# A change to a kernel

A Trainium2 kernel in raw Bass. Each change is traced through the code before it is run; then its result is given, and at the end why.

## The inputs

From the reference program:

~~~python
D_MODEL = 1024
BATCH = 1
SEQ = 256
DEPTH = 4
CTX_LEN = 256
GRID_W = 64
N_MIXERS = 3
EPS = 1e-6
NA_HEADS = 16
NA_HEAD_DIM = D_MODEL // NA_HEADS
NA_KH = 8
NA_KW = 16
NA_SCALE = NA_HEAD_DIM ** -0.5
RET_HEADS = 4
RET_QK_DIM = D_MODEL // RET_HEADS
RET_V_DIM = 2 * D_MODEL // RET_HEADS
RET_CHUNK = 128
ROPE_BASE = 10000.0
CONV_WIDTH = 31
FFN_HIDDEN = 2816
FFN_CONV_WIDTH = 3
N_NA_LAYERS = (DEPTH + 2) // 3
N_RET_LAYERS = (DEPTH + 1) // 3
N_CONV_LAYERS = DEPTH // 3
kernel_name = 'hybrid_na_retnet_conformer_dit'
F32 = jnp.float32
_drawn_inputs = setup_inputs
def setup_inputs(seed: int = 0) -> dict:
    key = jax.random.key(seed)
    ks = iter(jax.random.split(key, 48))
    D = D_MODEL
    def nrm(shape, scale):
        return jax.random.normal(next(ks), shape, F32) * scale
    base_logit = jnp.log(jnp.power(2.0, 5.0 + jnp.arange(RET_HEADS, dtype=F32)) - 1.0)
    return {
        'x': nrm((BATCH, SEQ, D), 1.0),
        'c': nrm((BATCH, D), 1.0),
        'ctx': nrm((BATCH, CTX_LEN, D), 1.0),
        'c_ctx': nrm((D,), 1.0),
        'ada_w': nrm((DEPTH, D, 6 * D), D ** -0.5),
        'ada_b': nrm((DEPTH, 6 * D), 0.02),
        'norm_mix': 1.0 + nrm((DEPTH, D), 0.1),
        'norm_ffn': 1.0 + nrm((DEPTH, D), 0.1),
        'na_w_qkv': nrm((N_NA_LAYERS, D, 3 * D), D ** -0.5),
        'na_w_o': nrm((N_NA_LAYERS, D, D), D ** -0.5),
        'na_q_gain': 1.0 + nrm((N_NA_LAYERS, NA_HEAD_DIM), 0.1),
        'na_k_gain': 1.0 + nrm((N_NA_LAYERS, NA_HEAD_DIM), 0.1),
        'na_rpb': nrm((N_NA_LAYERS, NA_HEADS, 2 * NA_KH - 1, 2 * NA_KW - 1), 0.1),
        'ret_w_q': nrm((N_RET_LAYERS, D, RET_HEADS * RET_QK_DIM), D ** -0.5),
        'ret_w_k': nrm((N_RET_LAYERS, D, RET_HEADS * RET_QK_DIM), D ** -0.5),
        'ret_w_v': nrm((N_RET_LAYERS, D, RET_HEADS * RET_V_DIM), D ** -0.5),
        'ret_w_g': nrm((N_RET_LAYERS, D, RET_HEADS * RET_V_DIM), D ** -0.5),
        'ret_w_o': nrm((N_RET_LAYERS, RET_HEADS * RET_V_DIM, D), (RET_HEADS * RET_V_DIM) ** -0.5),
        'ret_gn_gain': 1.0 + nrm((N_RET_LAYERS, RET_HEADS * RET_V_DIM), 0.1),
        'ret_decay_logit': base_logit + nrm((N_RET_LAYERS, 2, RET_HEADS), 0.1),
        'cv_w_pw1': nrm((N_CONV_LAYERS, D, 2 * D), D ** -0.5),
        'cv_b_pw1': nrm((N_CONV_LAYERS, 2 * D), 0.02),
        'cv_w_dw': nrm((N_CONV_LAYERS, CONV_WIDTH, D), CONV_WIDTH ** -0.5),
        'cv_b_dw': nrm((N_CONV_LAYERS, D), 0.02),
        'cv_ln_g': 1.0 + nrm((N_CONV_LAYERS, D), 0.1),
        'cv_ln_b': nrm((N_CONV_LAYERS, D), 0.02),
        'cv_w_pw2': nrm((N_CONV_LAYERS, D, D), D ** -0.5),
        'cv_b_pw2': nrm((N_CONV_LAYERS, D), 0.02),
        'ffn_w_up': nrm((DEPTH, D, 2 * FFN_HIDDEN), D ** -0.5),
        'ffn_w_dw': nrm((DEPTH, FFN_CONV_WIDTH, FFN_HIDDEN), FFN_CONV_WIDTH ** -0.5),
        'ffn_b_dw': nrm((DEPTH, FFN_HIDDEN), 0.02),
        'ffn_w_down': nrm((DEPTH, FFN_HIDDEN, D), FFN_HIDDEN ** -0.5),
    }
def setup_inputs(seed=0):
    import zlib
    import numpy as np
    out = dict(_drawn_inputs(seed))
    spreads = {}
    factors = {'na_q_gain': 4.091,
     'na_k_gain': 4.361,
     'na_rpb': 8.0,
     'cv_b_pw1': 8.0,
     'cv_b_dw': 8.0,
     'cv_ln_b': 8.0,
     'cv_b_pw2': 6.909,
     'ffn_b_dw': 3.375}
    for name, (base, spread) in spreads.items():
        noise = np.random.default_rng([zlib.crc32(name.encode()), seed]).standard_normal(out[name].shape)
        drawn = base * np.exp(spread * noise) if base else spread * noise
        out[name] = __import__('jax').numpy.asarray(drawn.astype(out[name].dtype))
    for name, factor in factors.items():
        out[name] = (out[name] * factor).astype(out[name].dtype)
    return out
~~~

## The kernel

This version passes the check below. Parts that the changes do not touch are left out, as marked.

~~~python
from contextlib import ExitStack
import numpy as np
import concourse.bass as bass
from concourse import mybir
F32 = mybir.dt.float32
F32R = mybir.dt.float32r
ALU = mybir.AluOpType
ACT = mybir.ActivationFunctionType
AX = mybir.AxisListType.X
P = 128
D = 1024
C = D // P
CTX = 256
SEQ = 256
T = CTX + SEQ
TB = T // P
DEPTH = 4
GRID_W = 64
EPS = 1e-6
ALL = slice(0, T)
# ... lines 21 to 23 left out
NA_HD = D // NA_HEADS
NA_KH = 8
NA_KW = 16
RPB_H = 2 * NA_KH - 1
RPB_W = 2 * NA_KW - 1
ROWS = SEQ // GRID_W
RET_HEADS = 4
RET_QK = D // RET_HEADS
RET_V = 2 * D // RET_HEADS
# ... lines 33 to 39 stand in the diff
SLOTS = 4
LEAD = 3
GROUP = 8 * P
ADA_SLICES = 6 * D // 512
ADA_FIRST = 4
QUAD = P // 4
V_BANKS = (6, 7, 0, 1), (2, 3, 4, 5)
FAR = 1e30
class Step:
    def __init__(self, first, per=0, i=0):
        self.first, self.per, self.i = first, per, i
        self.slot = first % SLOTS
        self.n = first + per * i
        self.lap = first // SLOTS + (per // SLOTS) * i
    def ahead(self, k):
        return Step(self.first + k, self.per, self.i)
# ... lines 56 to 59 left out
        p = {"mix": group, "mix_tile": tile, "mix_ready": ready}
# ... lines 61 to 88 left out
def bodies(engine, count, unroll=False):
    if unroll:
        yield from range(count)
    else:
        with engine.Fori(0, count) as i:
            yield i
def peeled(engine, count):
    yield 0, True
    if count > 1:
        with engine.Fori(1, count) as i:
            yield i, False
def build(nc, x, ada, weights, ada_in, ada_bias, gain, na_gain, rpb, na_mask, rope, decay, dist, gn_gain,
# ... lines 101 to 103 left out
    with ctx:
        def sb(name, shape, dt=F32):
            return ctx.enter_context(nc.sbuf_tensor(name, shape, dt))
        def sem(name):
            return ctx.enter_context(nc.semaphore(name))
        X = sb("X", [P, C, T])
        Hhi = sb("Hhi", [P, C, T], F32R)
        with nc.sbuf_tensor("O", [P, C, TB, P], F32) as O:
            pass
        Hlo = sb("Hlo", [P, C, T], F32R)
# ... lines 114 to 117 left out
        hb = sb("hb", [P, 2, T])
        total = sb("total", [P, T])
        square = sb("square", [P, 2, T])
        root = sb("root", [P, T])
        last_square = root
        diagonal = root
        token_root = sb("token_root", [P, 2 * TB])
        rows = sb("rows", [P, 512])
        mod = sb("mod", [P, 2, 6 * C, 2])
        scale = sb("scale", [P, 2, C, 2])
# ... lines 128 to 138 left out
        cvb = sb("cvb", [P, 6, C])
        cvf = sb("cvf", [P, C, CONV_W])
        fff = sb("fff", [P, DEPTH, FC, 4])
        one = sb("one", [P, P])
        one_head = sb("one_head", [P, P])
        ident = sb("ident", [P, P])
        picker = sb("picker", [P, 2])
        eps = sb("eps", [P, 1])
# ... lines 147 to 152 left out
        def region(*tensors):
            with ExitStack() as stack:
                return [stack.enter_context(nc.sbuf_tensor(n, s, dt)) for n, s, dt in tensors]
# ... lines 156 to 158 left out
        Ghi, Glo = region(("Ghi", [P, FC, T], F32R), ("Glo", [P, FC, T], F32R))
        _, ada_ring = region(("ring_skip", [P, RING], F32), ("ada_ring", [P, 4, GROUP], F32))
        QK, V, rel, prob, probT, Qz = region(
            ("QK", [P, 2 * C, T], F32), ("V", [P, TB, D], F32), ("rel", [P, NA_HEADS, 6, GRID_W], F32),
            ("prob", [P, 2, T], F32), ("probT", [P, 2, T], F32), ("Qz", [P, 2, T], F32))
        _, rel_in = region(("na_qk", [P, 2 * C * T], F32), ("rel_in", [P, NA_HEADS // 2 * 6, GRID_W], F32))
        _, na_sq, na_root = region(("na_skip", [P, 2 * C * T + TB * D + NA_HEADS * 6 * GRID_W], F32),
                                   ("na_sq", [P, 2, T], F32), ("na_root", [P, 4, T], F32))
        QKr, Vr, On, decay_t = region(
            ("QKr", [P, 2 * C, T], F32), ("Vr", [P, TB, 2 * D], F32), ("On", [P, TB, 2 * D], F32),
            ("decay_t", [P, 2, DIST_W], F32))
        OT, = region(("OT", [P, RET_VC, T], F32))
        Yhi, Ylo = region(("Yhi", [P, RET_VC, T], F32R), ("Ylo", [P, RET_VC, T], F32R))
# ... lines 172 to 180 stand in the diff
        ada_used = sem("ada_used")
        raw_loaded = [sem(f"raw_loaded{s}") for s in range(SLOTS)]
        first_loaded = sem("first_loaded")
        const_loaded = sem("const_loaded")
        x_loaded = sem("x_loaded")
        hi_split = sem("hi_split")
        lo_split = sem("lo_split")
        weights_used = sem("weights_used")
        tile_free = sem("tile_free")
# ... lines 190 to 198 left out
        norm_summed = sem("norm_summed")
# ... lines 200 to 215 left out
        scored = sem("scored")
        biased = sem("biased")
        peaked = sem("peaked")
        exped = sem("exped")
        p_turned = sem("p_turned")
        p_copied = sem("p_copied")
        attended = sem("attended")
        inverted = sem("inverted")
        o_stored = sem("o_stored")
        o_turned = sem("o_turned")
        rope_step = sem("rope_step")
# ... lines 227 to 234 left out
        gn_rstd = sem("gn_rstd")
        gn_done = sem("gn_done")
        gn_turned = sem("gn_turned")
        ot_copied = sem("ot_copied")
        gate_silu = sem("gate_silu")
# ... lines 240 to 252 stand in the diff
        ln_silu = sem("ln_silu")
        cv_y = sem("cv_y")
        ffn_tap = sem("ffn_tap")
        gelu_done = sem("gelu_done")
        g_hi = sem("g_hi")
        g_ready = sem("g_ready")
        out_stored = sem("out_stored")
# ... lines 260 to 270 stand in the diff
            p = layers[r // 2]
            return p["up_tile"] if r % 2 else p["mix_tile"]
        def token_blocks(tok):
            return (2, 3) if tok == XT else (0, 1, 2, 3)
        def halves(tok):
            return ((1, XT),) if tok == XT else ((0, CT), (1, XT))
        FIRST_CONSTS = [(ada_bias, bias_ada), (pick, picker), (ones, one), (identity, ident)]
        CONSTS = [(gain, gains), (na_gain, qk_gain), (na_mask, mask),
                  (rope, cos_sin), (decay, logit), (gn_gain, gn), (cv_bias, cvb), (cv_filter, cvf),
# ... lines 280 to 283 left out
        def _(sp):
            for src, dst in FIRST_CONSTS:
                full = dst[tuple(slice(None) for _ in dst.shape)]
                sp.dma_start(full, src).then_inc(first_loaded, 16)
# ... lines 288 to 296 left out
            def refill(first, laps, ada_after=(), ada_first=0):
                with sp.Fori(0, laps) as i:
                    for s in range(SLOTS):
                        sp.wait_ge(weights_used, first + s + 1 + SLOTS * i)
# ... lines 301 to 322 left out
            last = layers[-1]
# ... lines 324 to 327 left out
        def _(pool):
# ... lines 329 to 345 left out
            def pairs_staged(layer):
# ... lines 347 to 351 left out
                for half in range(2):
                    if half:
                        pool.wait_ge(rel_ready, 2 * j + 1)
                    for par in range(2):
                        for a in range(6):
                            at = (j * NA_HEADS + some * half) * RPB_H * RPB_W + (a + 5 - par) * RPB_W - 48
                            src = bass.AP(rpb.tensor, at, [[1, GRID_W], [RPB_H * RPB_W, some], [1, GRID_W]])
                            dst = rel_in[:, :, :].rearrange("p (h a) k -> p h a k", a=6)
# ... lines 360 to 367 left out
                pool.wait_ge(tile_free, FREE0 + layers[layer]["mix_tile"] + 2 * C)
# ... lines 369 to 372 left out
                for i in bodies(pool, C):
                    for par in range(2):
                        pool.wait_ge(scored, SCORED0 + u0 - n_units + n_units // 2 * (par + 1) + n_units * i)
# ... lines 376 to 379 left out
            g.memset(eps[:, :], EPS).then_inc(c_ready, 1)
# ... lines 381 to 384 left out
            for layer, p in enumerate(layers):
# ... lines 386 to 388 left out
                    out_tile = p["mix_tile"] + 24
                elif layer % 3 == 1:
                    def add(dst, a0, b0):
                        return g.tensor_tensor(dst, decay_t[:, 0, a0:a0 + CTX], decay_t[:, 1, b0:b0 + CTX], ALU.add)
                    for h in range(RET_HEADS):
                        if h:
                            pool.wait_ge(mask_made, 6 * h)
                        else:
                            pool.wait_ge(rope_step, 17)
                        g.dma_start(decay_t[:, :, :], dist).then_inc(dist_loaded, 16)
                        pool.wait_ge(decayed, 2 * h + 2)
                        for b, (left, right) in enumerate((((P, 3 * P), (3 * P, P)), ((0, 2 * P), (2 * P, 0)),
                                                           ((P, 3 * P), (0, 2 * P)))):
                            if h:
                                pool.wait_ge(ret_out, 3 * (h - 1) + b + 1)
                            add(A[b][:, CT], *left).then_inc(mask_made, 1)
                            add(A[b][:, XT], *right).then_inc(mask_made, 1)
# ... lines 406 to 428 stand in the diff
                    after_residual(r + 2, p["down_tile"], ALL)
        @block.tensor
        def _(pe):
            t = nc.tensor
            def three(dst, st, w, hi, lo, start, stop):
                t.matmul(dst, Whi[:, st.slot, w], hi, start=start, stop=False)
                t.matmul(dst, Whi[:, st.slot, w], lo, start=False, stop=False)
                return t.matmul(dst, Wlo[:, st.slot, w], hi, start=False, stop=stop)
# ... lines 437 to 440 left out
            def tile(index, static, groups, hi, lo, tok, ready=None):
                pe.wait_ge(tile_free, index + 1)
                dst, k, count = bank[static % 4], 0, sum(n for _, n in groups)
                for st, n in groups:
                    pe.wait_ge(lo_split, st.n + 1)
                    for q in range(n):
                        if ready:
                            pe.wait_ge(ready[0], ready[1] + k + 1)
                        last = three(dst[:, tok], st, slice(P * q, P * q + P), hi[:, k, tok], lo[:, k, tok],
                                     k == 0, k == count - 1)
                        k += 1
                    last.then_inc(weights_used, 1)
            def two_tiles(index, steps, tok, ready, counts=(1, 1)):
                pe.wait_ge(tile_free, index + 2)
                pe.wait_ge(lo_split, steps[1].n + 1)
                for k in range(C):
                    pe.wait_ge(h_ready, ready + k + 1)
                    for m in range(2):
                        last = three(bank[m][:, tok], steps[m], slice(P * k, P * k + P), Hhi[:, k, tok],
                                     Hlo[:, k, tok], k == 0, k == C - 1)
                        if k == C - 1 and counts[m]:
                            last.then_inc(weights_used, counts[m])
# ... lines 463 to 465 left out
            def ada_slice(first, per=0, i=0):
                for k in range(C):
                    if k % 2 == 0:
                        pe.wait_ge(ada_loaded[k // 2], 16 * (first - ADA_FIRST + 1) + 16 * per * i)
                    last = ada_product(bank[6], k, ada_ring[:, k // 2, 512 * (k % 2):512 * (k % 2) + 512])
                last.then_inc(ada_used, 1)
            def ada_cols(index):
                pe.wait_ge(rows_copied, index + 1)
                for q in range(4):
                    last = t.matmul(bank[7][:, 2 * q:2 * q + 2], rows[:, P * q:P * q + P], picker[:, :],
                                    start=True, stop=True)
                last.then_inc(cols_made, 1)
            def norm_sum(r, tok):
# ... lines 479 to 483 left out
                for b in token_blocks(tok):
                    last = t.matmul(bank[4][:, 2 * b:2 * b + 2], last_square[:, P * b:P * b + P], one[:, 0:2],
# ... lines 486 to 522 left out
                            two_tiles(p["mix_tile"], steps[:2], tok, p["mix_ready"])
# ... lines 524 to 526 left out
                                tile(p["mix_tile"] + k, m, [(steps[m], C)], Hhi, Hlo, tok)
# ... lines 528 to 569 left out
                            pe.wait_ge(tile_free, FREE0 + p["mix_tile"] + 2 * C + TB)
                        if first and s == 2:
                            pe.wait_ge(tile_free, FREE0 + p["mix_tile"] + 2 * C + 2 * TB)
# ... lines 573 to 600 left out
                        tile(p["mix_tile"] + 24 + m + 4 * i, m, [(Step(p["o"] + m, 4, i), C)], Hhi, Hlo, tok)
# ... lines 602 to 606 left out
            def retention(p):
                for i, first in peeled(pe, 4):
                    if first:
                        two_tiles(p["mix_tile"], [Step(p["mix"] + m) for m in range(2)], ALL, p["mix_ready"])
                    for m in range(2 if first else 0, 4):
                        tile(p["mix_tile"] + m + 4 * i, m, [(Step(p["mix"] + m, 4, i), C)], Hhi, Hlo, ALL)
                tokens_major(p["v"], 4, p["mix_tile"] + 16)
                pe.wait_ge(tile_free, FREE0 + p["mix_tile"] + 32)
                pe.wait_ge(rope_step, 17)
                def scores(h):
                    if h:
                        pe.wait_ge(weighted, 3 * h)
                    for kb in range(TB):
                        dst = bank[kb][:, :] if kb < 2 else bank[2][:, CTX * (kb - 2):CTX * (kb - 1)]
                        for d in range(2):
                            last = t.matmul(dst, QKr[:, C + 2 * h + d, P * kb:P * kb + P],
                                            QKr[:, 2 * h + d, ALL if kb < 2 else XT], start=d == 0, stop=d == 1)
                    last.then_inc(ret_scored, 1)
                def mix_values(h):
                    for kb in range(TB):
                        pe.wait_ge(weighted, 3 * h + min(kb, 2) + 1)
                        for b in range(0 if kb < 2 else 2, TB):
                            if h and kb == 0:
                                pe.wait_ge(gn_done, TB * (h - 1) + b + 1)
                            a = A[kb][:, P * b:P * b + P] if kb < 2 else \
                                A[2][:, CTX * (kb - 2) + P * (b - 2):CTX * (kb - 2) + P * (b - 1)]
                            last = t.matmul(bank[4 + b][:, :], a, Vr[:, kb, RET_V * h:RET_V * (h + 1)],
                                            start=kb == 0, stop=kb == (1 if b < 2 else 3))
                        if kb != 2:
                            last.then_inc(ret_out, 1)
# ... lines 637 to 642 left out
                    tile(p["mix_tile"] + 32 + m, m, [(Step(p["g"] + m), C)], Hhi, Hlo, ALL)
                pe.wait_ge(gn_done, TB * RET_HEADS)
                for c in range(RET_VC):
                    if c >= 4:
                        pe.wait_ge(ot_copied, c - 3)
                    for b in range(TB):
                        last = t.transpose(bank[4 + c % 4][:, P * b:P * b + P], On[:, b, P * c:P * c + P], ident[:, :])
                    last.then_inc(gn_turned, 1)
                for i, first in peeled(pe, 4):
                    for m in range(2 if first else 0, 4):
                        tile(p["mix_tile"] + 32 + m + 4 * i, m, [(Step(p["g"] + m, 4, i), C)], Hhi, Hlo, ALL)
                pe.wait_ge(tile_free, FREE0 + p["mix_tile"] + 48)
                for i in bodies(pe, 2):
                    for m in range(4):
# ... lines 657 to 678 stand in the diff
                    for m in range(2 if first else 0, 4):
                        tile(p["mix_tile"] + 16 + m + 4 * i, m, [(Step(p["o"] + m, 4, i), C)], Hhi, Hlo, ALL)
            def ffn(layer, p):
                last_layer = layer == DEPTH - 1
                tok = XT if last_layer else ALL
                r = 2 * layer + 1
                norm_sum(r, tok)
                norm_spread(r, tok)
                for i, first in peeled(pe, FC // 2):
                    steps = [Step(p["up"] + m, 4, i) for m in range(4)]
# ... lines 689 to 708 left out
            for s in range(ADA_FIRST):
                if s >= 2:
                    pe.wait_ge(rows_copied, s - 1)
                for k in range(C):
                    if k % 2 == 0:
                        pe.wait_ge(first_ada[4 * s + k // 2], 16)
                    last = ada_product(bank[5 + s % 2], k,
# ... lines 716 to 738 left out
        def _(act):
# ... lines 740 to 743 left out
            def split(st):
                st = st.ahead(LEAD)
                if not isinstance(st.n, int) or st.n < n_groups:
                    split_group(st)
# ... lines 748 to 771 left out
            def na(layer, p):
# ... lines 773 to 813 left out
                def pair(i, first):
# ... lines 815 to 833 left out
            def retention(p):
# ... lines 835 to 837 left out
                a.activation(small[:, 2, :], small[:, 1, :], ACT.Ln, bias=1.0).then_inc(lg_step, 1)
# ... lines 839 to 845 left out
                def decays(h):
                    act.wait_ge(dist_loaded, 16 * (h + 1))
                    for way in range(2):
                        lg = log_gamma[:, RET_HEADS * way + h:RET_HEADS * way + h + 1]
                        a.activation(decay_t[:, way, :], decay_t[:, way, :], ACT.Exp, scale=lg).then_inc(decayed, 1)
                decays(0)
                for h in range(RET_HEADS):
# ... lines 853 to 855 left out
                    act.wait_ge(gn_stat, 2 * TB * (h + 1))
                    a.activation(sd4[:, :], mv[:, :, 1], ACT.Sqrt, bias=eps[:, :]).then_inc(gn_root, 1)
                for c in range(RET_VC):
                    act.wait_ge(gn_turned, c + 1)
                    a.activation(OT[:, c, :], bank[4 + c % 4][:, :], ACT.Copy).then_inc(ot_copied, 1)
                a.preload_act_table(ACT.Silu)
                for i in bodies(act, 4):
                    for m in range(4):
                        st = Step(p["g"] + m, 4, i)
                        act.wait_ge(weights_used, st.n + 1)
                        a.activation(ring[m], bank[m][:, :], ACT.Silu).then_inc(gate_silu, 1)
                        split(st)
                        act.wait_ge(y_made, m + 1 + 4 * i)
                        a.activation(Yhi[:, m + 4 * i, :], ring[m], ACT.Copy).then_inc(y_hi, 1)
                a.preload_act_table(ACT.Sqrt)
                for i in bodies(act, 2):
# ... lines 872 to 896 stand in the diff
                    if c >= 2:
# ... lines 898 to 904 stand in the diff
                    a.activation(hb[:, c % 2, :], hb[:, c % 2, :], ACT.Silu, bias=cvb[:, 4, c:c + 1],
                                 scale=cvb[:, 3, c:c + 1]).then_inc(ln_silu, 1)
                    act.wait_ge(ln_silu, c + 1)
                    a.activation(Hhi[:, c, :], hb[:, c % 2, :], ACT.Copy).then_inc(h_hi, 1)
                a.preload_act_table(ACT.Sqrt)
                for i in bodies(act, 2):
                    for m in range(4):
                        split(Step(p["o"] + m, 4, i))
            def ffn(layer, p):
# ... lines 914 to 916 left out
                for i in bodies(act, FC // 2):
                    for m in range(4):
                        split(Step(p["up"] + m, 4, i))
                        k = m // 2
                        act.wait_ge(tile_free, FREE0 + p["up_tile"] + m + 1 + 4 * i)
                        if m % 2 == 0:
                            a.activation(cv[:, k, tok], cv[:, k, tok], ACT.Gelu_apprx_tanh).then_inc(gelu_done, 1)
                        else:
                            a.activation(Ghi[:, k + 2 * i, tok], cv[:, k, tok], ACT.Copy).then_inc(g_hi, 1)
# ... lines 926 to 953 left out
        def _(dve):
# ... lines 955 to 959 left out
            def split(st):
                st = st.ahead(LEAD)
                if not isinstance(st.n, int) or st.n < n_groups:
                    split_group(st)
# ... lines 964 to 1122 left out
            def retention(p):
# ... lines 1124 to 1132 left out
                for i in bodies(dve, 4):
                    for k in range(2):
# ... lines 1135 to 1146 left out
                        dve.wait_ge(tile_free, FREE0 + p["mix_tile"] + 2 * k + 2 + 4 * i)
                        v.tensor_tensor(QKr[:, j, XT], rope_t[:, 0, :], rope_t[:, 2, :], ALU.subtract)\
                            .then_inc(rope_step, 1)
                        v.tensor_tensor(QKr[:, j + 1, XT], rope_t[:, 1, :], rope_t[:, 3, :], ALU.add)\
                            .then_inc(rope_step, 1)
                        split(st)
                tokens_major(p["v"], 4, Vr)
                def weighted_scores(h):
                    dve.wait_ge(ret_scored, h + 1)
                    for b in range(3):
                        dve.wait_ge(mask_made, 6 * h + 2 * b + 2)
                        v.scalar_tensor_tensor(A[b], bank[b][:, :], RET_QK ** -0.5, A[b],
                                               ALU.mult, ALU.mult).then_inc(weighted, 1)
                weighted_scores(0)
                for h in range(RET_HEADS):
# ... lines 1162 to 1166 left out
                    dve.wait_ge(gn_stat, 2 * TB * h + TB)
# ... lines 1168 to 1170 left out
                    v.reciprocal(sd4[:, :], sd4[:, :]).then_inc(gn_rstd, 1)
                    dve.wait_ge(gn_rstd, h + 1)
                    for b in range(TB):
                        v.tensor_scalar(On[:, b, RET_V * h:RET_V * (h + 1)], bank[4 + b][:, :], mv[:, b, 0:1],
                                        sd4[:, b:b + 1], ALU.subtract, ALU.mult).then_inc(gn_done, 1)
                for i in bodies(dve, 4):
                    for m in range(4):
                        dve.wait_ge(gate_silu, m + 1 + 4 * i)
                        v.scalar_tensor_tensor(ring[m], OT[:, m + 4 * i, :], gn[:, bass.ds(m + 4 * i, 1)],
                                               ring[m], ALU.mult, ALU.mult).then_inc(y_made, 1)
                        dve.wait_ge(y_made, m + 1 + 4 * i)
                        split(Step(p["g"] + m, 4, i))
                        dve.wait_ge(y_hi, m + 1 + 4 * i)
                        v.tensor_tensor(Ylo[:, m + 4 * i, :], ring[m], Yhi[:, m + 4 * i, :].bitcast(F32),
# ... lines 1185 to 1235 stand in the diff
                        .then_inc(h_ready, 1)
# ... lines 1237 to 1243 stand in the diff
                for i in bodies(dve, 2):
                    for m in range(4):
                        st = Step(p["o"] + m, 4, i)
                        c = m + 4 * i
                        dve.wait_ge(weights_used, st.n + 1)
                        dve.wait_ge(tile_free, FREE0 + p["mix_tile"] + 16 + c - 1)
                        v.tensor_scalar(glu_s[:, m % 2, :], bank[m][:, :], cvb[:, 5, bass.ds(c, 1)], None, ALU.add)\
# ... lines 1251 to 1254 left out
            def ffn(layer, p):
# ... lines 1256 to 1258 left out
                for i in bodies(dve, FC // 2):
                    for m in range(4):
# ... lines 1261 to 1266 left out
                        dve.wait_ge(weights_used, st.n + 1)
                        if m % 2 == 0:
                            u3 = bank[m][:, :].rearrange("p (s n) -> p s n", s=2)[:, s0:2, :]
                            c3 = cv[:, k, :].rearrange("p (s n) -> p s n", s=2)[:, s0:2, :]
                            f = fff[:, layer, bass.ds(j, 1), :]
                            dve.wait_ge(g_ready, FC * layer + k + 1 + 2 * i)
                            v.tensor_scalar(c3, u3, f[:, 0, 1:2], f[:, 0, 3:4], ALU.mult, ALU.add).then_inc(ffn_tap, 1)
                            dve.wait_ge(ffn_tap, 2 * FC * layer + 2 * k + 1 + 4 * i)
                            v.scalar_tensor_tensor(c3[:, :, 1:], u3[:, :, :-1], f[:, 0, 0:1], c3[:, :, 1:],
                                                   ALU.mult, ALU.add).then_inc(ffn_tap, 1)
                            dve.wait_ge(ffn_tap, 2 * FC * layer + 2 * k + 2 + 4 * i)
                            v.scalar_tensor_tensor(c3[:, :, :-1], u3[:, :, 1:], f[:, 0, 2:3], c3[:, :, :-1],
                                                   ALU.mult, ALU.add).then_inc(tile_free, 1)
                            split(st)
                        else:
                            dve.wait_ge(gelu_done, FC * layer + k + 1 + 2 * i)
                            v.tensor_tensor(cv[:, k, tok], cv[:, k, tok], bank[m][:, tok], ALU.mult)\
                                .then_inc(tile_free, 1)
                            split(st)
                            dve.wait_ge(g_hi, FC * layer + k + 1 + 2 * i)
                            v.tensor_tensor(Glo[:, j, tok], cv[:, k, tok], Ghi[:, j, tok].bitcast(F32), ALU.subtract)\
# ... lines 1288 to 1295 stand in the diff
                dve.wait_ge(ada_rows_made, s + 1)
                v.tensor_copy(rows[:, :], bank[5 + s % 2][:, :]).then_inc(rows_copied, 1)
                ada_store(s, 0, s)
                if s == 2:
                    invert_root(0, ALL)
            dve.wait_ge(const_loaded, CONSTS_IN)
            v.tensor_scalar(qk_gain[:, :, 0:1], qk_gain[:, :, 0:1], NA_HD ** -0.5, None, ALU.mult)
# ... lines 1303 to 1346 left out
def _constants():
    col = np.arange(GRID_W)
    start = np.clip(col - NA_KW // 2, 0, GRID_W - NA_KW)
    inside = (col[None, :] >= start[:, None]) & (col[None, :] < start[:, None] + NA_KW)
# ... lines 1351 to 1400 left out
~~~

## The check

Each version is built for the chip and then run in the instruction-level simulator with its race detector on. The run must end, and the outputs must be finite and agree with the reference within bounds. A version can fail by a data race, a semaphore race, a deadlock, NaN or inf, wrong values, a read of memory that it has not written, or a refusal by the build. The simulator fills memory that was never written with NaN and refuses most reads of bytes that still belong to an earlier tile.

## Change 1, to the kernel above

~~~diff
--- before.py
+++ after.py
@@ -33,7 +33,8 @@
 RET_VC = 2 * D // P
 DIST_W = 5 * P
 CONV_W = 31
-POOL_TAPS = 12
+PE_TAPS = 12
+CONV_PAD = CONV_W // 2
 FFN_H = 2816
 FC = FFN_H // P
 DOWN = (8, 8, 6)
@@ -172,9 +173,11 @@
         _, rope_t = region(("ret_skip", [P, 2 * C * T + 2 * TB * 2 * D], F32), ("rope_t", [P, 4, SEQ], F32))
         A = [hb[:, 0, :], square[:, 0, :], square[:, 1, :]]
         ring = [hb[:, 0, :], hb[:, 1, :], square[:, 0, :], square[:, 1, :]]
-        U, odd, pooled, prods, Wc, glu_s, zeros, rstd = region(
-            ("U", [P, 2, T], F32), ("odd", [P, 2, T], F32), ("pooled", [P, 2, T], F32), ("prods", [P, 4, T], F32),
-            ("Wc", [P, C, T], F32), ("glu_s", [P, 2, T], F32), ("zeros", [P, T], F32), ("rstd", [P, T], F32))
+        U, Uhi, Ulo, odd, Wc, glu_s, Dhi, Dlo, w_hi, w_lo, one_d = region(
+            ("U", [P, 2, 2, CTX + 2 * CONV_PAD], F32), ("Uhi", [P, 2, 2, CTX + 2 * CONV_PAD], F32R),
+            ("Ulo", [P, 2, 2, CTX + 2 * CONV_PAD], F32R), ("odd", [P, 2, T], F32), ("Wc", [P, C, T], F32),
+            ("glu_s", [P, 2, T], F32), ("Dhi", [P, 2, PE_TAPS, P], F32R), ("Dlo", [P, 2, PE_TAPS, P], F32R),
+            ("w_hi", [P, C, PE_TAPS], F32R), ("w_lo", [P, C, PE_TAPS], F32R), ("one_d", [P, P], F32))
         bank = [ctx.enter_context(nc.psum_tensor(f"bank{b}", [P, 512], F32)) for b in range(8)]
         first_ada = [sem(f"first_ada{s}") for s in range(16)]
         ada_loaded = [sem(f"ada_loaded{s}") for s in range(4)]
@@ -240,13 +243,20 @@
         y_made = sem("y_made")
         y_hi = sem("y_hi")
         glu_sigmoid = sem("glu_sigmoid")
+        pads_cleared = sem("pads_cleared")
+        filter_split = sem("filter_split")
+        diag_made = sem("diag_made")
+        u_hi = sem("u_hi")
+        u_lo = sem("u_lo")
         tap_done = sem("tap_done")
-        tap_made = sem("tap_made")
-        tap_cleared = sem("tap_cleared")
-        tap_pooled = sem("tap_pooled")
+        taps_summed = sem("taps_summed")
+        conv_done = sem("conv_done")
         ln_used = sem("ln_used")
         ln_stat = sem("ln_stat")
-        ln_mean = sem("ln_mean")
+        ln_root = sem("ln_root")
+        ln_rstd = sem("ln_rstd")
+        ln_diagonal = sem("ln_diagonal")
+        ln_spread = sem("ln_spread")
         ln_centred = sem("ln_centred")
         ln_square = sem("ln_square")
         ln_scaled = sem("ln_scaled")
@@ -260,11 +270,10 @@
         FREE0 = 4
         SCORED0 = 8
         mid = CONV_W // 2
-        order = [mid] + [k for k in range(CONV_W) if k != mid]
-        taps, pool_taps = order[:CONV_W - POOL_TAPS], order[CONV_W - POOL_TAPS:]
-        TAP_STEPS = len(taps) + 2
+        pe_first = mid - PE_TAPS // 2
+        pe_taps = list(range(pe_first, pe_first + PE_TAPS))
+        taps = [k for k in range(CONV_W) if k not in pe_taps]
         SUM_STEPS = 1 + 2 * (C - 1)
-        TAP_FREE = TAP_STEPS + 1
         def norm_tokens(layer, part):
             return XT if layer == DEPTH - 1 and part == 1 else ALL
         def residual_end(r):
@@ -406,23 +415,9 @@
                     out_tile = p["mix_tile"] + 48
                 else:
                     pool.wait_ge(norm_summed, r + 1)
-                    g.memset(zeros[:, :], 0.0).then_inc(tap_cleared, 1)
-                    pool.wait_ge(tap_cleared, 1)
-                    for i in bodies(pool, 4):
-                        for k in range(2):
-                            c = 2 * i + k
-                            pool.wait_ge(tap_done, TAP_STEPS * (c - 1) + TAP_FREE)
-                            g.tensor_tensor(pooled[:, k, :], zeros[:, :], zeros[:, :], ALU.add).then_inc(tap_cleared, 1)
-                            pool.wait_ge(tap_cleared, c + 2)
-                            for n, tap in enumerate(pool_taps):
-                                shift = tap - mid
-                                lo, hi = max(0, -shift), min(CTX, CTX - shift)
-                                place = (POOL_TAPS * k + n) % 4
-                                acc = pooled[:, k, :].rearrange("p (s n) -> p s n", s=2)[:, :, lo:hi]
-                                made = prods[:, place, :].rearrange("p (s n) -> p s n", s=2)[:, :, lo:hi]
-                                pool.wait_ge(tap_made, POOL_TAPS * c + n + 1)
-                                pool.wait_ge(tap_pooled, 4 + POOL_TAPS * c + n)
-                                g.tensor_tensor(acc, acc, made, ALU.add).then_inc(tap_pooled, 1)
+                    for t in (U, Uhi, Ulo):
+                        g.memset(t[:, :, :, 0:CONV_PAD].bitcast(F32), 0.0).then_inc(pads_cleared, 1)
+                        g.memset(t[:, :, :, CTX + CONV_PAD:].bitcast(F32), 0.0).then_inc(pads_cleared, 1)
                     out_tile = p["mix_tile"] + 16
                 after_residual(r + 1, out_tile, norm_tokens(layer, 1))
                 if layer < DEPTH - 1:
@@ -657,22 +652,48 @@
                         tile(p["mix_tile"] + 48 + m + 4 * i, m,
                              [(Step(p["o"] + 2 * m, 8, i), 8), (Step(p["o"] + 2 * m + 1, 8, i), 8)], Yhi, Ylo, ALL)
             def conv(p):
-                for i, first in peeled(pe, 4):
-                    for k in range(2):
-                        steps = [Step(p["mix"] + 2 * k + m, 4, i) for m in range(2)]
-                        if first and k == 0:
-                            two_tiles(p["mix_tile"], steps, ALL, p["mix_ready"])
-                        else:
-                            for m in range(2):
-                                tile(p["mix_tile"] + 2 * k + m + 4 * i, 2 * k + m, [(steps[m], C)], Hhi, Hlo, ALL)
+                def gated(c):
+                    steps = [Step(p["mix"] + 2 * c + m) for m in range(2)]
+                    if c == 0:
+                        two_tiles(p["mix_tile"], steps, ALL, p["mix_ready"])
+                    else:
+                        for m in range(2):
+                            tile(p["mix_tile"] + 2 * c + m, 2 * c + m, [(steps[m], C)], Hhi, Hlo, ALL)
+                def taps_of(c):
+                    k = c % 2
+                    pe.wait_ge(diag_made, c + 1)
+                    pe.wait_ge(u_lo, c + 1)
+                    if c >= 2:
+                        pe.wait_ge(taps_summed, c - 1)
+                    for n, tap in enumerate(pe_taps):
+                        window = slice(tap, tap + CTX)
+                        hi, lo = Uhi[:, k, :, window], Ulo[:, k, :, window]
+                        dst = bank[6 + k][:, :].rearrange("p (s n) -> p s n", s=2)
+                        t.matmul(dst, Dhi[:, k, n, :], hi, start=n == 0, stop=False)
+                        t.matmul(dst, Dhi[:, k, n, :], lo, start=False, stop=False)
+                        last = t.matmul(dst, Dlo[:, k, n, :], hi, start=False, stop=n == PE_TAPS - 1)
+                    last.then_inc(conv_done, 1)
+                def mean_of(c):
+                    pe.wait_ge(taps_summed, c + 1)
+                    last = t.matmul(bank[4][:, :], one_d[:, :], Wc[:, c, :], start=c == 0, stop=c == C - 1)
+                    if c == C - 1:
+                        last.then_inc(ln_stat, 1)
+                gated(0)
                 for c in range(C):
-                    pe.wait_ge(tap_done, TAP_FREE + TAP_STEPS * (c + 1))
-                    last = t.matmul(bank[4][:, :], one[:, :], Wc[:, c, :], start=c == 0, stop=c == C - 1)
-                last.then_inc(ln_stat, 1)
+                    if c + 1 < C:
+                        gated(c + 1)
+                    taps_of(c)
+                    if c:
+                        mean_of(c - 1)
+                mean_of(C - 1)
                 for c in range(C):
                     pe.wait_ge(ln_square, c + 1)
-                    t.matmul(bank[5][:, :], one[:, :], square[:, c % 2, :], start=c == 0, stop=c == C - 1)\
-                        .then_inc(ln_used, 1)
+                    for b in range(TB):
+                        last = t.matmul(bank[5][:, 2 * b:2 * b + 2], square[:, c % 2, P * b:P * b + P], one[:, 0:2],
+                                        start=c == 0 and b == 0, stop=c == C - 1 and b == TB - 1)
+                    last.then_inc(ln_used, 1)
+                pe.wait_ge(ln_diagonal, 1)
+                t.matmul(bank[4][:, :], one[:, :], diagonal[:, :], start=True, stop=True).then_inc(ln_spread, 1)
                 for i, first in peeled(pe, 2):
                     if first:
                         two_tiles(p["mix_tile"] + 16, [Step(p["o"] + m) for m in range(2)], ALL, p["o_ready"])
@@ -872,25 +893,36 @@
                     for m in range(8):
                         split(Step(p["o"] + m, 8, i))
             def conv(p):
+                def diagonals(c):
+                    if c >= 2:
+                        act.wait_ge(conv_done, c - 1)
+                    for n in range(PE_TAPS):
+                        a.activation(Dhi[:, c % 2, n, :], ident[:, :], ACT.Identity,
+                                     scale=w_hi[:, c, n:n + 1].bitcast(F32))
+                        last = a.activation(Dlo[:, c % 2, n, :], ident[:, :], ACT.Identity,
+                                            scale=w_lo[:, c, n:n + 1].bitcast(F32))
+                    last.then_inc(diag_made, 1)
                 a.preload_act_table(ACT.Sigmoid)
-                for i in bodies(act, 4):
-                    for k in range(2):
-                        c = 2 * i + k
-                        steps = [Step(p["mix"] + 2 * k + m, 4, i) for m in range(2)]
-                        act.wait_ge(weights_used, steps[1].n + 1)
-                        a.activation(glu_s[:, k, :], bank[2 * k + 1][:, :], ACT.Sigmoid,
-                                     bias=cvb[:, 1, bass.ds(c, 1)]).then_inc(glu_sigmoid, 1)
-                        act.wait_ge(tile_free, FREE0 + p["mix_tile"] + 2 * k + 1 + 4 * i)
-                        for n, tap in enumerate(pool_taps):
-                            shift = tap - mid
-                            lo, hi = max(0, -shift), min(CTX, CTX - shift)
-                            place = (POOL_TAPS * k + n) % 4
-                            act.wait_ge(tap_pooled, POOL_TAPS * c + n + 1)
-                            a.activation(prods[:, place, :].rearrange("p (s n) -> p s n", s=2)[:, :, lo:hi],
-                                         U[:, k, :].rearrange("p (s n) -> p s n", s=2)[:, :, lo + shift:hi + shift],
-                                         ACT.Identity, scale=cvf[:, bass.ds(c, 1), tap]).then_inc(tap_made, 1)
-                            if n in (4, 7):
-                                split(steps[0 if n == 4 else 1])
+                a.activation(w_hi[:, :, :], cvf[:, :, pe_first:pe_first + PE_TAPS], ACT.Copy).then_inc(filter_split, 1)
+                act.wait_ge(filter_split, 2)
+                diagonals(0)
+                for c in range(C):
+                    k = c % 2
+                    steps = [Step(p["mix"] + 2 * c + m) for m in range(2)]
+                    act.wait_ge(weights_used, steps[1].n + 1)
+                    a.activation(glu_s[:, k, :], bank[2 * k + 1][:, :], ACT.Sigmoid,
+                                 bias=cvb[:, 1, c:c + 1]).then_inc(glu_sigmoid, 1)
+                    act.wait_ge(tile_free, FREE0 + p["mix_tile"] + 2 * c + 1)
+                    if c == 0:
+                        act.wait_ge(pads_cleared, 6)
+                    if c >= 2:
+                        act.wait_ge(conv_done, c - 1)
+                    a.activation(Uhi[:, k, :, CONV_PAD:CONV_PAD + CTX], U[:, k, :, CONV_PAD:CONV_PAD + CTX],
+                                 ACT.Copy).then_inc(u_hi, 1)
+                    for m in range(2):
+                        split(steps[m])
+                    if c + 1 < C:
+                        diagonals(c + 1)
                 a.preload_act_table(ACT.Sqrt)
                 for c in range(C):
                     act.wait_ge(ln_centred, c + 1)
@@ -898,7 +930,8 @@
                         act.wait_ge(ln_used, c - 1)
                     a.activation(square[:, c % 2, :], Wc[:, c, :], ACT.Square).then_inc(ln_square, 1)
                 act.wait_ge(ln_used, C)
-                a.activation(root[:, :], bank[5][:, :], ACT.Sqrt, bias=eps[:, :], scale=1.0 / D).then_inc(ln_mean, 1)
+                a.activation(token_root[:, :], bank[5][:, 0:2 * TB], ACT.Sqrt, bias=eps[:, :], scale=1.0 / D)\
+                    .then_inc(ln_root, 1)
                 a.preload_act_table(ACT.Silu)
                 for c in range(C):
                     act.wait_ge(ln_scaled, c + 1)
@@ -1185,51 +1218,62 @@
                                         ALU.subtract).then_inc(tile_free, 1)
                 projected(1, p["o"], 2, 8, ALL)
             def conv(p):
-                u3 = U[:, :, :].rearrange("p k (s n) -> p k s n", s=2)
                 w4 = Wc[:, :, :].rearrange("p c (s n) -> p c s n", s=2)
                 z4 = odd[:, :, :].rearrange("p k (s n) -> p k s n", s=2)
-                for i in bodies(dve, 4):
-                    for k in range(2):
-                        c = 2 * i + k
-                        steps = [Step(p["mix"] + 2 * k + m, 4, i) for m in range(2)]
-                        dve.wait_ge(glu_sigmoid, c + 1)
-                        v.scalar_tensor_tensor(U[:, k, :], bank[2 * k][:, :], cvb[:, 0, bass.ds(c, 1)], glu_s[:, k, :],
-                                               ALU.add, ALU.mult).then_inc(tile_free, 1)
-                        dve.wait_ge(tile_free, FREE0 + p["mix_tile"] + 2 * k + 1 + 4 * i)
-                        dve.sem_inc(tile_free, 1)
-                        done = TAP_FREE + TAP_STEPS * c
-                        for n, tap in enumerate(taps):
-                            w = cvf[:, bass.ds(c, 1), tap]
+                inside = slice(CONV_PAD, CONV_PAD + CTX)
+                def add_pe_taps(c):
+                    dve.wait_ge(conv_done, c + 1)
+                    dve.wait_ge(tap_done, (len(taps) + 1) * (c + 1))
+                    v.scalar_tensor_tensor(Wc[:, c, :], bank[6 + c % 2][:, :], cvb[:, 2, c:c + 1], odd[:, c % 2, :],
+                                           ALU.add, ALU.add).then_inc(taps_summed, 1)
+                v.tensor_scalar(one_d[:, :], one[:, :], 1.0 / D, None, ALU.mult)
+                dve.wait_ge(filter_split, 1)
+                v.tensor_tensor(w_lo[:, :, :], cvf[:, :, pe_first:pe_first + PE_TAPS], w_hi[:, :, :].bitcast(F32),
+                                ALU.subtract).then_inc(filter_split, 1)
+                dve.wait_ge(pads_cleared, 6)
+                for c in range(C):
+                    k = c % 2
+                    steps = [Step(p["mix"] + 2 * c + m) for m in range(2)]
+                    dve.wait_ge(glu_sigmoid, c + 1)
+                    pair = glu_s[:, k, :].rearrange("p (s n) -> p s n", s=2)
+                    v.scalar_tensor_tensor(U[:, k, :, inside], bank[2 * k][:, :].rearrange("p (s n) -> p s n", s=2),
+                                           cvb[:, 0, c:c + 1], pair, ALU.add, ALU.mult).then_inc(tile_free, 1)
+                    dve.wait_ge(tile_free, FREE0 + p["mix_tile"] + 2 * c + 1)
+                    dve.sem_inc(tile_free, 1)
+                    done = (len(taps) + 1) * c
+                    for n, tap in enumerate(taps):
+                        w = cvf[:, c, tap:tap + 1]
+                        acc = w4[:, c, :, :] if n % 2 == 0 else z4[:, k, :, :]
+                        if n < 2:
+                            v.tensor_scalar(acc, U[:, k, :, tap:tap + CTX], w, None, ALU.mult).then_inc(tap_done, 1)
+                        else:
                             shift = tap - mid
                             lo, hi = max(0, -shift), min(CTX, CTX - shift)
-                            acc = w4[:, c, :, :] if n % 2 == 0 else z4[:, k, :, :]
-                            src = u3[:, k, :, lo + shift:hi + shift]
-                            if n == 0:
-                                v.tensor_scalar(acc, src, w, cvb[:, 2, bass.ds(c, 1)], ALU.mult, ALU.add)\
-                                    .then_inc(tap_done, 1)
-                            elif n == 1:
-                                v.memset(z4[:, k, :, 0:lo], 0.0)
-                                v.tensor_scalar(acc[:, :, lo:hi], src, w, None, ALU.mult).then_inc(tap_done, 1)
-                            else:
-                                dve.wait_ge(tap_done, done + n - 1)
-                                v.scalar_tensor_tensor(acc[:, :, lo:hi], src, w, acc[:, :, lo:hi], ALU.mult, ALU.add)\
-                                    .then_inc(tap_done, 1)
-                            if n in (5, 8):
-                                split(steps[0 if n == 5 else 1])
-                        dve.wait_ge(tap_done, done + len(taps))
-                        v.tensor_tensor(Wc[:, c, :], Wc[:, c, :], odd[:, k, :], ALU.add).then_inc(tap_done, 1)
-                        dve.wait_ge(tap_pooled, 4 + POOL_TAPS * (c + 1))
-                        dve.wait_ge(tap_done, done + len(taps) + 1)
-                        v.tensor_tensor(Wc[:, c, :], Wc[:, c, :], pooled[:, k, :], ALU.add).then_inc(tap_done, 1)
+                            dve.wait_ge(tap_done, done + n - 1)
+                            v.scalar_tensor_tensor(acc[:, :, lo:hi], U[:, k, :, lo + tap:hi + tap], w, acc[:, :, lo:hi],
+                                                   ALU.mult, ALU.add).then_inc(tap_done, 1)
+                        if n == 1:
+                            dve.wait_ge(u_hi, c + 1)
+                            v.tensor_tensor(Ulo[:, k, :, inside], U[:, k, :, inside],
+                                            Uhi[:, k, :, inside].bitcast(F32), ALU.subtract).then_inc(u_lo, 1)
+                        if n in (3, 8):
+                            split(steps[0 if n == 3 else 1])
+                        if n == 14 and c:
+                            add_pe_taps(c - 1)
+                    dve.wait_ge(tap_done, done + len(taps))
+                    v.tensor_tensor(odd[:, k, :], odd[:, k, :], Wc[:, c, :], ALU.add).then_inc(tap_done, 1)
+                add_pe_taps(C - 1)
                 dve.wait_ge(ln_stat, 1)
-                v.tensor_scalar(rstd[:, :], bank[4][:, :], 1.0 / D, None, ALU.mult).then_inc(ln_mean, 1)
-                dve.wait_ge(ln_mean, 1)
                 for c in range(C):
-                    v.tensor_tensor(Wc[:, c, :], Wc[:, c, :], rstd[:, :], ALU.subtract).then_inc(ln_centred, 1)
-                dve.wait_ge(ln_centred, C)
-                dve.wait_ge(ln_mean, 2)
-                v.reciprocal(rstd[:, :], root[:, :]).then_inc(ln_mean, 1)
-                dve.wait_ge(ln_mean, 3)
+                    v.tensor_tensor(Wc[:, c, :], Wc[:, c, :], bank[4][:, :], ALU.subtract).then_inc(ln_centred, 1)
+                dve.wait_ge(ln_root, 1)
+                v.reciprocal(token_root[:, :], token_root[:, :]).then_inc(ln_rstd, 1)
+                dve.wait_ge(ln_rstd, 1)
+                v.tensor_tensor(diagonal[:, :].rearrange("p (b n) -> p b n", n=P),
+                                ident[:, None, :].to_broadcast([P, TB, P]),
+                                token_root[:, ::2].unsqueeze(2).to_broadcast([P, TB, P]), ALU.mult)\
+                    .then_inc(ln_diagonal, 1)
+                dve.wait_ge(ln_spread, 1)
                 def low(c):
                     dve.wait_ge(h_hi, p["o_ready"] + c + 1)
                     v.tensor_tensor(Hlo[:, c, :], hb[:, c % 2, :], Hhi[:, c, :].bitcast(F32), ALU.subtract)\
@@ -1237,7 +1281,7 @@
                 for c in range(C):
                     if c >= 2:
                         dve.wait_ge(h_ready, p["o_ready"] + c - 1)
-                    v.tensor_tensor(hb[:, c % 2, :], Wc[:, c, :], rstd[:, :], ALU.mult).then_inc(ln_scaled, 1)
+                    v.tensor_tensor(hb[:, c % 2, :], Wc[:, c, :], bank[4][:, :], ALU.mult).then_inc(ln_scaled, 1)
                     if c:
                         low(c - 1)
                 low(C - 1)
@@ -1288,8 +1332,7 @@
                                 .then_inc(g_ready, 1)
                 projected(layer, p["down"], 3, 12, tok, True, p["ada"])
             dve.sem_inc(tile_free, FREE0)
-            for s, n in ((g_ready, 2), (rope_step, 1), (scored, SCORED0), (tap_done, TAP_FREE), (tap_pooled, 4),
-                         (exped, 4), (p_copied, 2), (o_stored, 4), (p_turned, 2), (attended, 2)):
+            for s, n in ((g_ready, 2), (rope_step, 1), (scored, SCORED0), (exped, 4), (p_copied, 2), (o_stored, 4), (p_turned, 2), (attended, 2)):
                 dve.sem_inc(s, n)
             dve.wait_ge(first_loaded, 16 * len(FIRST_CONSTS))
             for s in range(4):
~~~

### Trace

1. Hunks in order.
   - Constants: `POOL_TAPS` becomes `PE_TAPS = 12`, plus `CONV_PAD` = 15.
   - Region: `pooled, prods, zeros, rstd` go; padded `U, Uhi, Ulo`, diagonals `Dhi, Dlo`, `w_hi, w_lo`, `one_d` come.
   - Semaphores: four removed, eleven added.
   - Tap lists: `pe_taps`, `taps`.
   - Pool: the tap additions become six pad memsets.
   - PE: `gated`, `taps_of`, `mean_of`, token sums in bank 5, spread into bank 4.
   - ACT: diagonals, `Uhi`, `token_root`.
   - DVE: 19 taps, `Ulo`, `add_pe_taps`, layer norm from bank 4.
   - Start: the seeds of `tap_done` and `tap_pooled` are removed.

2. Space. The old region holds 11264 words. The new one holds 3·1144 + 1024 + 4096 + 1024 + 2·3072 + 2·96 + 128 = 16040 words. `Ghi` and `Glo` take 2·22·512 = 22528 words over the same base, so the region does not raise the maximum. `ada_ring` begins at `RING`, whose value is left out.

3. Tap indices. `mid` = 15, so `pe_first` = 9, `pe_taps` = 9..20 and `taps` = 0..8, 21..30, which is 19. The window `slice(tap, tap + CTX)` reads padded position j + tap, token j + tap − 15, as the convolution needs. The last PE tap ends at 276 of 286. DVE n=0 and n=1 read whole windows including zero pads. For n=2, lo = 13 and the source starts at 15; for tap 30, hi = 241 and the source ends at 271. All are inside.

4. Are the pads written before being read, and after the old contents are dead? Pool waits `norm_summed, r + 1`, the same guard the removed `zeros` memset had, then makes six memsets, each adding one. ACT (at c=0) and DVE wait `pads_cleared, 6`, a total no partial completion reaches. PE reads `Uhi` after `u_lo`, which follows both waits. Pads and insides are disjoint.

5. Filter split. ACT writes `w_hi` and raises `filter_split` to 1; DVE waits 1, writes `w_lo`, raises it to 2; ACT waits 2 before `diagonals(0)`. There is no cycle. `ident` and `one` arrive under `first_loaded`, which DVE awaits at the start; ACT inherits that through its wait for 2. The scales are `[P, 1]` fp32 views, and the diagonal products are rounded into F32R as values already in F32R. Region writes by ACT and DVE follow that layer's norm phase, whose lines are left out.

6. Gate and U. c=0 fills banks 0 and 1, c=1 banks 2 and 3, c=2 banks 0 and 1. `tile` waits `tile_free` ≥ index+1, which with `FREE0` = 4 means the tile four back is free. DVE adds one with U, awaits it, and adds the second; it has already awaited ACT's sigmoid on the odd bank. `glu_s[k]` at c=2 is overwritten after chunk 0's U, because bank reuse already required that.

7. Double buffers. `Uhi[k]` at c=2 waits `conv_done` ≥ 1, the end of `taps_of(0)`. `Ulo[k]` follows `u_hi` ≥ 3, which carries the same order. `Dhi` and `Dlo` for c=2 wait `conv_done` ≥ 1. Bank 6 at c=2 waits `taps_summed` ≥ 1, after DVE read bank 6 for c=0. U at c=2 follows DVE's own earlier reads and, through `u_hi`, ACT's read. At c=7 the thresholds are 6 for `conv_done` and `taps_summed`, all earlier work.

8. Can the three engines block each other? PE order: gated(0), gated(1), taps(0), gated(2), taps(1), mean(0), and so on. gated(c+1) needs group mix+2c+3, split by ACT after `Uhi(c)` and by DVE at n=3 of chunk c. ACT needs taps(c−2) before it, already issued. At n=14 DVE waits `conv_done` ≥ c, meaning taps(c−1), which sits after gated(c); gated(c) needed splits from chunk c−1, done. taps(c) needs diagonals made at the end of ACT iteration c−1, which wait for taps(c−2). mean(c−1) needs `taps_summed` ≥ c, from n=14 of chunk c, whose gate is already finished. At the end mean(7) needs the trailing `add_pe_taps(7)`, which waits for `conv_done` = 8. Every edge points to earlier work.

9. DVE counts. Chunk c starts at 20c; tap n waits `done + n - 1`, which covers tap n−2 on the same accumulator. The sum waits 20c+19 and leaves 20(c+1), exactly what `add_pe_taps` waits for. Removing the seed `TAP_FREE` therefore agrees with the new base of zero. Tap n=1 of chunk c+2 overwrites `odd[k]` after `add_pe_taps(c)`, whose read is covered by DVE's own wait for `done + len(taps)` in chunk c+1, since that counts taps issued after it. The final write adds bias, PE part and `odd` once each, with one PSUM tensor input.

10. PSUM flags. Does a second group clear a live one? Bank 6+k has `start` only at n=0. Bank 4 has `start` at c=0 and no other writer inside the chain. In bank 5 only c=0, b=0 starts: the Trainium skill's page on PSUM says `first_mm` clears the bank's bits, so b=1..3 overwrite at c=0 and accumulate afterwards. The eight columns are correctly formed.

11. Bank 6 and 7 were used by the ada work. The first tap waits for `u_lo`, raised by DVE after its earlier copies. Concurrent chunks use opposite banks, so taps into one do not meet a DVE read of it. Bank 4's first mean follows `taps_summed` ≥ 1, after the norm; the bank collision rule is met there too.

12. Layer norm. `one_d` carries no increment, but PE's mean awaits a later increment of DVE, whose queue is strict FIFO by the Trainium skill. Bank 4 then holds the mean. Centring waits `ln_stat`. ACT squares, PE sums tokens, `token_root` holds sqrt(sum/D + eps), DVE inverts it after `ln_root` and awaits `ln_rstd`. The diagonal product spreads rstd into bank 4 after `ln_diagonal`, which follows all centring reads. The removed `ln_centred, C` wait is replaced by the chain `ln_square`, `ln_used`, `ln_root`, `ln_spread`.

13. Operands. The F32 memsets of F32R tiles write exact zeros; whether the builder insists on an F32R producer is not stated by the Trainium skill. Moving windows start at odd multiples of 4 bytes, which element alignment allows. The semaphores grow by a net seven; the full count is not visible.

14. Weighing: no fault follows from the printed lines. The riskiest new access is PE reading `Uhi` and `Ulo` while ACT and DVE refill the same half two chunks later; `act.wait_ge(conv_done, c - 1)`, inherited through `u_hi`, closes it. The remaining doubt is a builder rule on the bitcast memsets. The forecast is a pass.

Verdict before the run: it passes the check (chance of passing: 81 in 100).

### Result

The version passed the check. It also gave the right result on a Trainium2 chip.

## Why change 1 passed

A near version failed with a data race:

~~~text
RaceCondition: Single-core race (core 0)
WRITE(U) without proper synchronization with prior op READ(Ghi) which is PE instruction #6517, but this WRITE is only synchronized with PE instructions through #6514.
Prior Instruction I-5942 :  PE Matmult out=[dt.float32@bank3_set:[[512, 128], [1, 512]]] in=[dt.float32r@Ghi_set:[[11264, 128], [1, 512]], dt.float32r@Wlo_set+1024:[[4096, 128], [1, 128]]] start_tensor_calc=False stop_tensor_calc=False tile_size=(128, 128) tile_position=(0, 0) 
Current Instruction I-1341 :  PL Memset out=[dt.float32@U_set:[[1144, 128], [286, 4], [1, 15]]] mode=Const constant=0  update:S[pads_cleared]++1
~~~

From that version to this one:

~~~diff
--- before.py
+++ after.py
@@ -415,4 +415,5 @@
                     out_tile = p["mix_tile"] + 48
                 else:
+                    pool.wait_ge(norm_summed, r + 1)
                     for t in (U, Uhi, Ulo):
                         g.memset(t[:, :, :, 0:CONV_PAD].bitcast(F32), 0.0).then_inc(pads_cleared, 1)
~~~

The easiest place to break is Pool's first write into memory that held other data. The region calls place `U` and `Ghi` at one base, so clearing `U`'s pads overwrites part of `Ghi`, which the feed-forward down projection reads as its moving operand. The memsets `g.memset(t[:, :, :, 0:CONV_PAD].bitcast(F32), 0.0)` depend on no other conv work, so Pool could reach them early.

The line that holds them is `pool.wait_ge(norm_summed, r + 1)`. The near version differs by this line alone. Its message names the pair: PE instruction #6517 reading `Ghi`, against the Pool memset of `U` that raises `pads_cleared`. Pool was ordered with PE only through #6514, so that read of `Ghi` could still be running.

`norm_summed` is a semaphore, and the lines that raise it are left out. The two runs show that waiting for its count `r + 1` puts the memsets after those reads: they differ by this wait alone, and the race is reported only without it. The rule is from the message: a write to shared bytes must be ordered after the prior engine's read. In the kernel before the change, the same wait stood before the memset of `zeros`.

Pad readers are then covered by `wait_ge(pads_cleared, 6)` on ACT and DVE.

The trace in hindsight. Step 4 decided it: it names `pool.wait_ge(norm_summed, r + 1)` as the guard of the pad memsets and asks whether the old contents are dead. It closes this mostly because the removed `zeros` memset had the same guard; it does not follow `Ghi`'s last reader, and the lines raising `norm_summed` are left out.

Step 13 is false in "Moving windows start at odd multiples of 4 bytes": the taps are 9 to 20, so six starts are odd and six even; all are still element-aligned.

Step 14 ranks the `Uhi` refill as riskiest; the near run shows the pad memset over `Ghi` as the one that failed.

Steps 5, 11 and 13 rest partly on left-out lines. The pass settles step 13's doubts: the build takes the bitcast memsets and the semaphore count.

To carry over. When new buffers reuse another phase's region, look at the first write by an engine with no data dependency on that phase, here Pool's pad memsets, and find the wait that puts it after the old tensor's last read.
